# Setup zero fill of the unused sample rows in the query and value caches, moved between engines in phase A

A Trainium2 kernel in raw Bass, reviewed for correctness before it was run.

## The reference

~~~python
import jax, jax.numpy as jnp
from jax import lax
import numpy as np
D_MODEL = 1024
BATCH = 1
SEQ = 1024
DEPTH = 1
DEC_BATCH = 1
DEC_SEQ = 64
PAST_LEN = 128
CHUNK = 64
D_MIX = D_MODEL
D_ATTN = D_MIX // 2
D_CONV = D_MIX - D_ATTN
HEAD_DIM = 64
N_HEADS = D_ATTN // HEAD_DIM
CONV_WIDTH = 31
CONV_STATE = CONV_WIDTH - 1
Q_BLOCK = 128
PEER_HEADS = 8
PEER_NKEYS = 128
PEER_EXPERTS = PEER_NKEYS * PEER_NKEYS
PEER_QDIM = 256
PEER_HALF = PEER_QDIM // 2
PEER_TOPK = 16
PEER_TOK_BLOCK = 128
D_IN_PROJ = 3 * D_ATTN + N_HEADS + 2 * D_CONV
RMS_EPS = 1e-6
LN_EPS = 1e-5
kernel_name = 'hymba_conformer_fox_peer_stream_step'
def rms_norm(x, g):
    xf = x.astype(jnp.float32)
    y = xf * lax.rsqrt(jnp.mean(xf * xf, axis=-1, keepdims=True) + RMS_EPS)
    return (y * g.astype(jnp.float32)).astype(x.dtype)
def layer_norm(x, g, b):
    xf = x.astype(jnp.float32)
    mu = jnp.mean(xf, axis=-1, keepdims=True)
    xc = xf - mu
    var = jnp.mean(xc * xc, axis=-1, keepdims=True)
    y = xc * lax.rsqrt(var + LN_EPS) * g.astype(jnp.float32) + b.astype(jnp.float32)
    return y.astype(x.dtype)
def fox_attention(q, k, v, logf, k_past, v_past, logf_past):
    B, T, H, Dh = q.shape
    P = k_past.shape[1]
    L = P + T
    k_all = jnp.concatenate([k_past, k], axis=1).astype(jnp.float32)
    v_all = jnp.concatenate([v_past, v], axis=1).astype(jnp.float32)
    c_all = jnp.cumsum(jnp.concatenate([logf_past, logf], axis=1).astype(jnp.float32), axis=1)
    c_k = jnp.transpose(c_all, (0, 2, 1))
    key_pos = jnp.arange(L)
    qb = Q_BLOCK if T % Q_BLOCK == 0 else T
    nb = T // qb
    scale = HEAD_DIM ** -0.5
    q_blocks = jnp.transpose((q.astype(jnp.float32) * scale).reshape(B, nb, qb, H, Dh), (1, 0, 2, 3, 4))
    cq_blocks = jnp.transpose(c_all[:, P:].reshape(B, nb, qb, H), (1, 0, 3, 2))
    qpos_blocks = (P + jnp.arange(T)).reshape(nb, qb)
    def one_block(args):
        q_blk, cq, qpos = args
        s = jnp.einsum('bqhd,bkhd->bhqk', q_blk, k_all)
        s = s + cq[..., :, None] - c_k[:, :, None, :]
        s = jnp.where(key_pos[None, None, None, :] <= qpos[None, None, :, None], s, -jnp.inf)
        p = jax.nn.softmax(s, axis=-1)
        return jnp.einsum('bhqk,bkhd->bqhd', p, v_all)
    o = lax.map(one_block, (q_blocks, cq_blocks, qpos_blocks))
    return jnp.transpose(o, (1, 0, 2, 3, 4)).reshape(B, T, H * Dh).astype(q.dtype)
def conv_module(a, gate, conv_past, w_dw, b_dw, ln_g, ln_b):
    u = a * jax.nn.sigmoid(gate)
    u_full = jnp.concatenate([conv_past.astype(u.dtype), u], axis=1)
    y = lax.conv_general_dilated(u_full, w_dw[:, None, :].astype(u.dtype), window_strides=(1,),
                                 padding='VALID', dimension_numbers=('NWC', 'WIO', 'NWC'),
                                 feature_group_count=u.shape[-1])
    y = layer_norm(y + b_dw, ln_g, ln_b)
    return jax.nn.silu(y), u_full[:, -CONV_STATE:]
def peer_ffn(x, w_pq, sub_keys, u_emb, v_emb):
    B, T, D = x.shape
    n = B * T
    pad = (-n) % PEER_TOK_BLOCK
    xt = jnp.pad(x.reshape(n, D), ((0, pad), (0, 0)))
    nb = xt.shape[0] // PEER_TOK_BLOCK
    keys = sub_keys.astype(jnp.float32)
    def block(xb):
        t = xb.shape[0]
        q = (xb @ w_pq).astype(jnp.float32).reshape(t, PEER_HEADS, 2, PEER_HALF)
        s = jnp.einsum('thpd,phkd->thpk', q, keys)
        top_s, top_i = lax.top_k(s, PEER_TOPK)
        cand_s = (top_s[:, :, 0, :, None] + top_s[:, :, 1, None, :]).reshape(t, PEER_HEADS, PEER_TOPK * PEER_TOPK)
        cand_i = (top_i[:, :, 0, :, None] * PEER_NKEYS + top_i[:, :, 1, None, :]).reshape(t, PEER_HEADS, PEER_TOPK * PEER_TOPK)
        best_s, best_j = lax.top_k(cand_s, PEER_TOPK)
        expert = jnp.take_along_axis(cand_i, best_j, axis=-1)
        g = jax.nn.softmax(best_s, axis=-1)
        h = jnp.einsum('td,thkd->thk', xb, u_emb[expert])
        act = (g * jax.nn.gelu(h.astype(jnp.float32), approximate=False)).astype(xb.dtype)
        return jnp.einsum('thk,thkd->td', act, v_emb[expert])
    out = lax.map(block, xt.reshape(nb, PEER_TOK_BLOCK, D))
    return out.reshape(nb * PEER_TOK_BLOCK, D)[:n].reshape(B, T, D)
def hybrid_layer(x, k_past, v_past, logf_past, conv_past, g_mix, w_in, b_f, w_dw, b_dw, ln_g, ln_b,
                 w_out, g_ffn, w_pq, sub_keys, u_emb, v_emb):
    B, T, _ = x.shape
    h = rms_norm(x, g_mix)
    z = h @ w_in
    o1 = D_ATTN; o2 = 2 * D_ATTN; o3 = 3 * D_ATTN; o4 = o3 + N_HEADS; o5 = o4 + D_CONV
    q, k, v, f_logit, a, gate = jnp.split(z, [o1, o2, o3, o4, o5], axis=-1)
    q = q.reshape(B, T, N_HEADS, HEAD_DIM)
    k = k.reshape(B, T, N_HEADS, HEAD_DIM)
    v = v.reshape(B, T, N_HEADS, HEAD_DIM)
    logf = jax.nn.log_sigmoid((f_logit + b_f).astype(jnp.float32))
    attn = fox_attention(q, k, v, logf, k_past, v_past, logf_past)
    conv, conv_state = conv_module(a, gate, conv_past, w_dw, b_dw, ln_g, ln_b)
    x = x + jnp.concatenate([attn, conv], axis=-1) @ w_out
    x = x + peer_ffn(rms_norm(x, g_ffn), w_pq, sub_keys, u_emb, v_emb)
    return x, k, v, logf.astype(x.dtype), conv_state
def setup_inputs(seed: int = 0) -> dict:
    key = jax.random.key(seed)
    ks = jax.random.split(key, 24)
    f32 = jnp.float32
    nrm = lambda i, shape, s: jax.random.normal(ks[i], shape, f32) * s
    return {
        'x_prompt': nrm(0, (BATCH, SEQ, D_MODEL), 1.0),
        'x_sample': nrm(1, (DEC_BATCH, DEC_SEQ, D_MODEL), 1.0),
        'cache_k': nrm(2, (DEPTH, DEC_BATCH, PAST_LEN, N_HEADS, HEAD_DIM), 1.0),
        'cache_v': nrm(3, (DEPTH, DEC_BATCH, PAST_LEN, N_HEADS, HEAD_DIM), 1.0),
        'cache_logf': jax.nn.log_sigmoid(3.0 + nrm(4, (DEPTH, DEC_BATCH, PAST_LEN, N_HEADS), 0.5)),
        'state_conv': nrm(5, (DEPTH, DEC_BATCH, CONV_STATE, D_CONV), 0.5),
        'g_mix': 1.0 + nrm(6, (DEPTH, D_MODEL), 0.01),
        'w_in': nrm(7, (DEPTH, D_MODEL, D_IN_PROJ), D_MODEL ** -0.5),
        'b_f': 3.0 + nrm(8, (DEPTH, N_HEADS), 0.5),
        'w_dw': nrm(9, (DEPTH, CONV_WIDTH, D_CONV), CONV_WIDTH ** -0.5),
        'b_dw': nrm(10, (DEPTH, D_CONV), 0.01),
        'ln_g': 1.0 + nrm(11, (DEPTH, D_CONV), 0.01),
        'ln_b': nrm(12, (DEPTH, D_CONV), 0.01),
        'w_out': nrm(13, (DEPTH, D_MIX, D_MODEL), D_MIX ** -0.5),
        'g_ffn': 1.0 + nrm(14, (DEPTH, D_MODEL), 0.01),
        'w_pq': nrm(15, (DEPTH, D_MODEL, PEER_HEADS * PEER_QDIM), D_MODEL ** -0.5),
        'sub_keys': nrm(16, (DEPTH, 2, PEER_HEADS, PEER_NKEYS, PEER_HALF), PEER_HALF ** -0.5),
        'u_emb': nrm(17, (DEPTH, PEER_EXPERTS, D_MODEL), D_MODEL ** -0.5),
        'v_emb': nrm(18, (DEPTH, PEER_EXPERTS, D_MODEL), PEER_HEADS ** -0.5),
        'g_final': 1.0 + nrm(19, (D_MODEL,), 0.01),
    }
def reference(x_prompt, x_sample, cache_k, cache_v, cache_logf, state_conv, g_mix, w_in, b_f, w_dw, b_dw,
              ln_g, ln_b, w_out, g_ffn, w_pq, sub_keys, u_emb, v_emb, g_final):
    xp, xs = x_prompt, x_sample
    bp = xp.shape[0]
    kp_l, vp_l, fp_l, cp_l, ks_l, vs_l, fs_l, cs_l = [], [], [], [], [], [], [], []
    for l in range(DEPTH):
        w = (g_mix[l], w_in[l], b_f[l], w_dw[l], b_dw[l], ln_g[l], ln_b[l], w_out[l], g_ffn[l],
             w_pq[l], sub_keys[l], u_emb[l], v_emb[l])
        empty_kv = jnp.zeros((bp, 0, N_HEADS, HEAD_DIM), xp.dtype)
        empty_f = jnp.zeros((bp, 0, N_HEADS), jnp.float32)
        zero_conv = jnp.zeros((bp, CONV_STATE, D_CONV), xp.dtype)
        xp, kp, vp, fp, cp = hybrid_layer(xp, empty_kv, empty_kv, empty_f, zero_conv, *w)
        xs, ks_, vs_, fs_, cs_ = hybrid_layer(xs, cache_k[l], cache_v[l], cache_logf[l], state_conv[l], *w)
        kp_l.append(kp); vp_l.append(vp); fp_l.append(fp); cp_l.append(cp)
        ks_l.append(ks_); vs_l.append(vs_); fs_l.append(fs_); cs_l.append(cs_)
    y_prompt = rms_norm(xp, g_final)
    y_sample = rms_norm(xs, g_final)
    return (y_prompt, y_sample,
            jnp.stack(kp_l), jnp.stack(vp_l), jnp.stack(fp_l), jnp.stack(cp_l),
            jnp.stack(ks_l), jnp.stack(vs_l), jnp.stack(fs_l), jnp.stack(cs_l))
_drawn_inputs = setup_inputs
def setup_inputs(seed=0):
    import zlib
    import numpy as np
    out = dict(_drawn_inputs(seed))
    spreads = {}
    factors = {'cache_logf': 178.624,
     'g_mix': 4.077,
     'b_dw': 11.899,
     'ln_g': 25.58,
     'ln_b': 26.133,
     'g_ffn': 17.059,
     'g_final': 181.68,
     'cache_k': 3.908,
     'cache_v': 3.18}
    for name, (base, spread) in spreads.items():
        noise = np.random.default_rng([zlib.crc32(name.encode()), seed]).standard_normal(out[name].shape)
        drawn = base * np.exp(spread * noise) if base else spread * noise
        out[name] = __import__('jax').numpy.asarray(drawn.astype(out[name].dtype))
    for name, factor in factors.items():
        out[name] = (out[name] * factor).astype(out[name].dtype)
    return out
~~~

## The kernel before

This version failed with a data race:

~~~text
RaceCondition: Serialization hazard (Pool instruction with Q7 core 4 writing SBUF partitions 64-79 then Pool instruction with Q7 core 0 writing SBUF partitions 64-79): the earlier instruction is Pool instruction #12 and engine Pool is only synchronized with Pool instructions through #11 when the current instruction issues; two Q7 cores both reading, or both writing, the same 16 SBUF partitions at the same time can corrupt data and hang the Pool engine (seen on trn2 hardware). Make the Pool engine wait for the earlier instruction's completion before it issues the current one.
Earlier instruction:
I-143 :  PL TensorScalarAffineSelect out=[dt.float32@w_out_sb_set+5376:[[8192, 128], [1, 128]]] in=[R[Pool_val_1065353216_144], dt.float32@w_out_sb_set+5376:[[8192, 128], [1, 128]]] base=-127 pattern=[[0, 128]] channel_multiplier=1 compare_op=AluOpType.not_equal fill_value=nan  update:S[consts_a]++1
Current instruction:
I-146 :  PL Memset out=[dt.float32@queries_set+299008:[[4608, 64], [1, 512]]] mode=Const constant=0 
~~~

Parts that the change does not touch are left out, as marked.

~~~python
from contextlib import ExitStack
import numpy as np
import concourse.bass as bass
from concourse import mybir
F32 = mybir.dt.float32
U32 = mybir.dt.uint32
ALU = mybir.AluOpType
ACT = mybir.ActivationFunctionType
AX = mybir.AxisListType
P = 128
BANK = 512
MASKED = -1e30
RMS_EPS = 1e-6
LN_EPS = 1e-5
LEAST = -87.0
class Named:
    pass
class Chain:
    def __init__(self, eng, sem, base=0, held=None):
        self.eng, self.sem, self.base, self.n, self.held = eng, sem, base, 0, held
    def wait(self, sem, value):
        self.eng.wait_ge(sem, value)
        if self.held is not None:
            self.eng.sem_inc(self.held, 1)
    def link(self, ins):
        ins.then_inc(self.sem, 1)
        self.n += 1
# ... lines 28 to 36 left out
def sizes(x_prompt, x_sample, cache_k, w_in, w_dw, w_pq, sub_keys, uv_emb):
# ... lines 38 to 47 left out
    s.NB = s.T // P
    s.SAMPLE_KB = s.NB + 1
    s.NKB = s.NB + 2
    s.PH = sub_keys.shape[2]
# ... lines 52 to 57 left out
def build(nc, x_prompt, x_sample, cache_k, cache_v, cache_logf, state_conv, g_mix, w_in, b_f, w_dw, b_dw,
# ... lines 59 to 68 left out
    d.x1 = nc.dram_tensor("x1_rows", (P, s.D), F32, kind="Internal").ap()
    d.xn2 = nc.dram_tensor("xn2_rows", (P, s.D), F32, kind="Internal").ap()
    d.catT = nc.dram_tensor("cat_turned", (s.NB + 1, P, s.DCH, P), F32, kind="Internal").ap()
    with ExitStack() as ctx:
        g = Named()
        g.ident = ctx.enter_context(nc.sbuf_tensor("ident", [P, P], F32))
        g.neg_half = ctx.enter_context(nc.sbuf_tensor("neg_half", [P, 1], F32))
        g.w_out = ctx.enter_context(nc.sbuf_tensor("w_out_sb", [P, s.DCH, s.D], F32))
        g.ps = ctx.enter_context(nc.psum_tensor("ps", [P, 8, BANK], F32))
# ... lines 78 to 82 left out
def caches(nc, s, ctx):
    c = Named()
    def sb(name, shape):
        return ctx.enter_context(nc.sbuf_tensor(name, shape, F32))
    c.keysT = sb("keysT", [s.HD + 1, s.H, s.NKB * P])
    c.values = sb("values", [P, s.NKB, s.DA])
    c.queries = sb("queries", [P, s.NB + 1, s.DA])
    c.convT = sb("convT", [P, s.CCH, (s.NB + 1) * P])
    c.cum = sb("cum", [P, s.NB + 1, s.H])
# ... lines 92 to 97 left out
def phase_a(nc, s, d, g, c):
    with ExitStack() as ctx:
        def sb(name, shape):
            return ctx.enter_context(nc.sbuf_tensor(name, shape, F32))
        def sem(name):
            return ctx.enter_context(nc.semaphore(name))
        COLS = {}
# ... lines 105 to 108 left out
        ORDER = ("gate", "a", "f", "k", "q", "v")
        NPROJ = len(ORDER)
        HALO = s.TAPS - 1
        NVEC = s.DCH + 3 * s.CCH
# ... lines 113 to 126 left out
        V_HIGH = s.DCH - 2
# ... lines 128 to 169 left out
        ln_ready = sem("ln_ready")
        logf_ready = sem("logf_ready")
        cum_psum = sem("cum_psum")
        cum_ready = sem("cum_ready")
        kaug_ready = sem("kaug_ready")
        q_ready = sem("q_ready_a")
        k_ready = sem("k_ready")
        v_ready = sem("v_ready")
        kT_psum = sem("kT_psum")
        kT_ready = sem("kT_ready")
        k_stored = sem("k_stored")
        v_stored = sem("v_stored")
        misc_stored = sem("misc_stored")
        act_chain, dve_chain, pool_chain = sem("act_chain_a"), sem("dve_chain_a"), sem("pool_chain_a")
        pool_held = sem("pool_held_a")
        ps = g.ps
        BLOCKS = s.NB + 1
        HB, GATE, A_, F_, Q_, K_, V_ = 0, 2, 3, 4, 5, 6, 7
        PARTS = [(slice(x * s.TS, (x + 1) * s.TS), slice(x * (BANK // 2), (x + 1) * (BANK // 2))) for x in range(2)]
        assert s.DA == s.DC == BANK
        BANK_OF = {"gate": GATE, "a": A_, "f": F_, "q": Q_, "k": K_, "v": V_}
        KTB, UTB = 2, 0
        PAST = 1
        block = ctx.enter_context(nc.Block())
        @block.sync
        def _(sp):
            sp.dma_start(x[:, :], d.x_prompt[0, 0:P, :]).then_inc(x_here, 16)
            sp.dma_start(vecs[0:s.DCH, :], d.g_mix[0].rearrange("(c p) -> c p", p=P)).then_inc(small_here, 16)
            for i, v in enumerate((d.b_dw, d.ln_g, d.ln_b)):
                lo = s.DCH + i * s.CCH
                sp.dma_start(vecs[lo:lo + s.CCH, :], v[0].rearrange("(c p) -> c p", p=P)).then_inc(small_here, 16)
            sp.dma_start(taps[:, :], d.w_dw[0]).then_inc(small_here, 16)
            sp.dma_start(state[:, :], d.state_conv[0, 0]).then_inc(small_here, 16)
            sp.dma_start(bf[:, :], d.b_f[0].partition_broadcast(P)).then_inc(small_here, 16)
            sp.dma_start(k_aug[:, :, 0:s.HD], d.cache_k[0, 0]).then_inc(past_here, 16)
            sp.dma_start(logf_past[:, :], d.cache_logf[0, 0]).then_inc(past_here, 16)
            sp.dma_start(c.values[:, s.NB, :], d.cache_v[0, 0].rearrange("t h e -> t (h e)")).then_inc(past_here, 16)
            w_rows = d.w_in[0].rearrange("(c p) n -> p c n", p=P)
            for name in ORDER:
                lo, width = COLS[name]
                if name == "v":
                    sp.dma_start(w_v[:, :, :], w_rows[:, 0:V_HIGH, lo:lo + width]).then_inc(w_here[name], 16)
                    sp.dma_start(w_v_low, w_rows[:, V_HIGH:s.DCH, lo:lo + width]).then_inc(w_here[name], 16)
                else:
                    to = lo - s.DA if lo > COLS["v"][0] else lo
                    sp.dma_start(w_in[:, :, to:to + width], w_rows[:, :, lo:lo + width]).then_inc(w_here[name], 16)
            def stores(b, kb, k_out, v_out, rows):
                sp.wait_ge(k_ready, b + 2)
                sp.dma_start(k_out, k_aug[0:rows, :, 0:s.HD]).then_inc(k_stored, 16)
                sp.wait_ge(v_ready, b + 2)
                sp.dma_start(v_out, c.values[0:rows, kb, :]).then_inc(v_stored, 16)
            def prompt_stores(b):
                if isinstance(b, int):
                    v = c.values[:, b, :]
                else:
                    v = c.values[:, bass.ds(b, 1), :].rearrange("p a n -> p (a n)")
                sp.wait_ge(k_ready, b + 2)
                sp.dma_start(k_rows[bass.ds(b * P, P)], k_aug[:, :, 0:s.HD]).then_inc(k_stored, 16)
                sp.wait_ge(v_ready, b + 2)
                sp.dma_start(v_rows[bass.ds(b * P, P), :], v).then_inc(v_stored, 16)
            sp.sem_inc(k_stored, 16)
            k_rows = d.k_prompt[0, 0]
            v_rows = d.v_prompt[0, 0].rearrange("t h e -> t (h e)")
            with sp.Fori(0, s.NB - 1) as b:
                sp.wait_ge(xn_ready, b + 1)
                sp.dma_start(x[:, :], d.x_prompt[0, bass.ds((b + 1) * P, P), :]).then_inc(x_here, 16)
                prompt_stores(b)
            sp.wait_ge(xn_ready, s.NB)
            sp.dma_start(x[0:s.TS, :], d.x_sample[0]).then_inc(x_here, 16)
            prompt_stores(s.NB - 1)
            sp.wait_ge(u_ready, 1 + s.NB)
            sp.dma_start(d.conv_prompt[0, 0], u[P - HALO:P, :]).then_inc(misc_stored, 16)
            stores(s.NB, s.SAMPLE_KB, d.k_sample[0, 0], d.v_sample[0, 0].rearrange("t h e -> t (h e)"), s.TS)
            sp.wait_ge(u_ready, 1 + BLOCKS)
            for rows, cols in PARTS:
                sp.dma_start(d.conv_sample[0, 0][:, cols], u[rows.stop - HALO:rows.stop, cols]).then_inc(misc_stored, 16)
            sp.wait_ge(logf_ready, 1 + 2 * BLOCKS)
            sp.dma_start(d.logf_prompt[0, 0].rearrange("(b p) h -> p b h", p=P), logfs[:, 0:s.NB, :]).then_inc(misc_stored, 16)
            sp.dma_start(d.logf_sample[0, 0], logfs[0:s.TS, s.NB, :]).then_inc(misc_stored, 16)
            sp.wait_ge(k_stored, 16 * (1 + BLOCKS))
            sp.wait_ge(v_stored, 16 * BLOCKS)
            sp.wait_ge(misc_stored, 80)
        @block.gpsimd
        def _(pool):
            chain = Chain(pool, pool_chain, held=pool_held)
            chain.link(nc.gpsimd.memset(g.ident[:, :], 0.0))
            nc.gpsimd.affine_select(out=g.ident[:, :], in_=g.ident[:, :], compare_op=ALU.not_equal, fill=1.0,
                                    base=0, pattern=[[-1, P]], channel_multiplier=1).then_inc(consts, 1)
            nc.gpsimd.memset(g.neg_half[:, :], -0.5)
            chain.link(nc.gpsimd.memset(upto[:, :], 1.0))
            nc.gpsimd.affine_select(out=upto[:, :], in_=upto[:, :], compare_op=ALU.is_ge, fill=0.0,
                                    base=0, pattern=[[1, P]], channel_multiplier=-1).then_inc(consts, 1)
            chain.link(nc.gpsimd.memset(last_row[:, :], 0.0))
            nc.gpsimd.affine_select(out=last_row[:, :], in_=last_row[:, :], compare_op=ALU.not_equal, fill=1.0,
                                    base=1 - P, pattern=[[0, P]], channel_multiplier=1).then_inc(consts, 1)
            for t in (c.queries[s.TS:P, s.NB, :], c.values[s.TS:P, s.SAMPLE_KB, :]):
                nc.gpsimd.memset(t, 0.0)
            pool.wait_ge(past_here, 48)
            pool.wait_ge(cum_ready, 1)
            nc.gpsimd.tensor_scalar(k_aug[:, :, s.HD], cum_past[:, :], -1.0, None, ALU.mult).then_inc(kaug_ready, 1)
            SETUP_LINKS = chain.n
            LINKS = 3
            def rms_scale(b):
                chain.wait(ms_ready, b + 1)
                nc.gpsimd.tensor_tensor(out=rstd[:, :], in0=ms[:, :], in1=g.neg_half[:, :], op=ALU.pow).then_inc(rstd_ready, 1)
            def log_forget(b, blk):
                chain.wait(ez_ready, b + 1)
                chain.link(nc.gpsimd.tensor_scalar(pz[:, 0, :], ez[:, :], 1.0, -1.0, ALU.add, ALU.add))
                nc.gpsimd.tensor_tensor(out=pz[:, 1, :], in0=ez[:, :], in1=pz[:, 0, :], op=ALU.subtract)
                chain.wait(ln_ready, b + 1)
                chain.link(nc.gpsimd.tensor_scalar(pz[:, 3, :], z[:, :], 0.0, None, ALU.min))
                chain.link(nc.gpsimd.tensor_tensor(out=pz[:, 2, :], in0=ln[:, :], in1=pz[:, 1, :], op=ALU.add))
                chain.wait(cum_psum, b + 1)
                nc.gpsimd.tensor_tensor(out=logf[:, :], in0=pz[:, 3, :], in1=pz[:, 2, :], op=ALU.subtract).then_inc(logf_ready, 1)
                chain.wait(logf_ready, 2 * b + 2)
                nc.gpsimd.tensor_copy(blk(logfs), logf[:, :]).then_inc(logf_ready, 1)
            pool.sem_inc(logf_ready, 1)
            rms_scale(0)
            with pool.Fori(0, s.NB) as b:
                chain.at(SETUP_LINKS + b * LINKS)
                blk = lambda t: t[:, bass.ds(b, 1), :].rearrange("p a n -> p (a n)")
                rms_scale(b + 1)
                log_forget(b, blk)
                assert chain.n == LINKS
            chain.at(SETUP_LINKS + s.NB * LINKS)
            log_forget(s.NB, lambda t: t[:, s.NB, :])
        @block.scalar
        def _(act):
            chain = Chain(act, act_chain)
            act.wait_ge(setup_psum, 3)
            nc.scalar.copy(c.tapsT[:, :, :], ps[:, Q_, 0:s.CCH * s.TAPS].rearrange("p (c j) -> p c j", c=s.CCH)).then_inc(setup_sb, 1)
            nc.scalar.copy(c.vecT[:, :], ps[:, K_, 0:NVEC]).then_inc(setup_sb, 1)
            nc.scalar.copy(stateT[:, :, :], ps[:, V_, 0:s.CCH * HALO].rearrange("p (c j) -> p c j", c=s.CCH)).then_inc(setup_sb, 1)
            act.wait_ge(cum_psum, 1)
            nc.scalar.copy(cum_past[:, :], ps[:, F_, s.H:2 * s.H]).then_inc(cum_ready, 1)
            def keys_out(kcount, kb):
                act.wait_ge(kT_psum, kcount)
                for i in range(2):
                    src = ps[0:s.HD + 1, KTB + i, :].rearrange("p (h t) -> p h t", t=P)
                    ins = nc.scalar.copy(c.keysT[:, 4 * i:4 * i + 4, bass.ds(kb * P, P)], src)
                ins.then_inc(kT_ready, 1)
            def row_scale(b):
                act.wait_ge(x_here, 16 * (b + 1))
                chain.link(nc.scalar.activation(xn[:, :], x[:, :], ACT.Square, accum_out=ss[:, :]))
                nc.scalar.activation(ms[:, :], ss[:, :], ACT.Copy, bias=RMS_EPS, scale=1.0 / s.D).then_inc(ms_ready, 1)
            def normed(b):
                act.wait_ge(rstd_ready, b + 1)
                nc.scalar.mul(xn[:, :], x[:, :], rstd[:, 0:1]).then_inc(xn_ready, 1)
            def each(b, op, dst, src):
                if not isinstance(b, int):
                    return op(dst, src)
                for rows, cols in PARTS:
                    ins = op(dst[0:s.TS, cols], src[rows, cols])
                return ins
            def iteration(b, kb, q_dst, v_dst, cum_dst, prepare_next):
                act.wait_ge(setup_sb, 2)
                for i in range(s.DCH):
                    if i % 4 == 0:
                        act.wait_ge(hT_psum, 2 * b + i // 4 + 1)
                    nc.scalar.mul(hT[:, i, :], ps[:, HB + i // 4, (i % 4) * P:(i % 4 + 1) * P], c.g_mix[:, i:i + 1]).then_inc(hT_ready, 1)
                if prepare_next:
                    row_scale(b + 1)
                act.wait_ge(proj_psum, NPROJ * b + 1)
                act.wait_ge(u_ready, b + 1)
                if isinstance(b, int):
                    for rows, cols in PARTS:
                        ins = nc.scalar.activation(sig[rows, cols], ps[rows, GATE, cols], ACT.Sigmoid)
                else:
                    ins = nc.scalar.activation(sig[:, :], ps[:, GATE, :], ACT.Sigmoid)
                ins.then_inc(sig_ready, 1)
                if prepare_next:
                    normed(b + 1)
                act.wait_ge(z_ready, b + 1)
                act.wait_ge(logf_ready, 2 * b + 1)
                chain.link(nc.scalar.activation(az[:, :], z[:, :], ACT.Abs))
                nc.scalar.activation(ez[:, :], az[:, :], ACT.Exp, scale=-1.0).then_inc(ez_ready, 1)
                act.wait_ge(ez_ready, b + 1)
                nc.scalar.activation(ln[:, :], ez[:, :], ACT.Ln, bias=1.0).then_inc(ln_ready, 1)
                act.wait_ge(proj_psum, NPROJ * b + 4)
                act.wait_ge(kT_psum, PAST + b)
                act.wait_ge(k_stored, 16 * b + 16)
                if isinstance(b, int):
                    for x, (rows, cols) in enumerate(PARTS):
                        heads = slice(x * (s.H // 2), (x + 1) * (s.H // 2))
                        ins = nc.scalar.copy(k_aug[0:s.TS, heads, 0:s.HD], ps[rows, K_, cols].rearrange("p (h e) -> p h e", e=s.HD))
                else:
                    ins = nc.scalar.copy(k_aug[:, :, 0:s.HD], ps[:, K_, :].rearrange("p (h e) -> p h e", e=s.HD))
                ins.then_inc(k_ready, 1)
                act.wait_ge(cum_psum, PAST + b + 1)
                nc.scalar.mul(k_aug[:, :, s.HD], ps[:, F_, s.H:2 * s.H], -1.0).then_inc(kaug_ready, 1)
                nc.scalar.copy(cum[:, :], ps[:, F_, s.H:2 * s.H]).then_inc(cum_ready, 1)
                nc.scalar.copy(cum_dst, ps[:, F_, s.H:2 * s.H])
                act.wait_ge(proj_psum, NPROJ * b + 5)
                each(b, lambda dst, src: nc.scalar.mul(dst, src, s.HD ** -0.5), q_dst, ps[:, Q_, :]).then_inc(q_ready, 1)
                keys_out(PAST + b + 1, kb)
                act.wait_ge(proj_psum, NPROJ * b + 6)
                each(b, nc.scalar.copy, v_dst, ps[:, V_, :]).then_inc(v_ready, 1)
            keys_out(PAST, s.NB)
            for free in (q_ready, k_ready, v_ready):
                act.sem_inc(free, 1)
            row_scale(0)
            normed(0)
            SETUP_LINKS, LINKS = chain.n, 2
            with act.Fori(0, s.NB) as b:
                chain.at(SETUP_LINKS + b * LINKS)
                iteration(b, b, c.queries[:, bass.ds(b, 1), :].rearrange("p a n -> p (a n)"),
                          c.values[:, bass.ds(b, 1), :].rearrange("p a n -> p (a n)"),
                          c.cum[:, bass.ds(b, 1), :].rearrange("p a n -> p (a n)"), True)
                assert chain.n == LINKS
            chain.at(SETUP_LINKS + s.NB * LINKS)
            iteration(s.NB, s.SAMPLE_KB, c.queries[:, s.NB, :], c.values[:, s.SAMPLE_KB, :], c.cum[:, s.NB, :], False)
        @block.tensor
        def _(pe):
            pe.wait_ge(consts, 3)
            pe.wait_ge(small_here, 16 * 7)
            for i in range(s.CCH):
                pe.transpose(ps[:, Q_, i * s.TAPS:(i + 1) * s.TAPS], taps[:, i * P:(i + 1) * P], g.ident[0:s.TAPS, 0:s.TAPS])
            pe.transpose(ps[:, K_, 0:NVEC], vecs[:, :], g.ident[0:NVEC, 0:NVEC])
            for i in range(s.CCH):
                ins = pe.transpose(ps[:, V_, i * HALO:(i + 1) * HALO], state[:, i * P:(i + 1) * P], g.ident[0:HALO, 0:HALO])
            ins.then_inc(setup_psum, 3)
            pe.wait_ge(past_here, 48)
            pe.matmul(ps[:, F_, s.H:2 * s.H], upto[:, :], logf_past[:, :], start=True, stop=True).then_inc(cum_psum, 1)
            def keys_in(kcount):
                pe.wait_ge(kaug_ready, kcount)
                for h in range(s.H):
                    ins = pe.transpose(ps[0:s.HD + 1, KTB + h // 4, (h % 4) * P:(h % 4 + 1) * P], k_aug[:, h, :], g.ident[:, :])
                ins.then_inc(kT_psum, 1)
            def iteration(b, cum_before):
                pe.wait_ge(uT_ready, b + 1)
                pe.wait_ge(xn_ready, b + 1)
                for i in range(s.DCH):
                    ins = pe.transpose(ps[:, HB + i // 4, (i % 4) * P:(i % 4 + 1) * P], xn[:, i * P:(i + 1) * P], g.ident[:, :])
                    if i % 4 == 3:
                        ins.then_inc(hT_psum, 1)
                for name in ORDER:
                    width = COLS[name][1]
                    pe.wait_ge(w_here[name], 32 if name == "v" else 16)
                    if name == "gate":
                        pe.wait_ge(kT_ready, PAST + b)
                    if name == "f":
                        pe.wait_ge(cum_ready, PAST + b)
                    if name == "q":
                        pe.wait_ge(q_ready, b + 1)
                    if name == "k":
                        pe.wait_ge(k_ready, b + 1)
                    if name == "v":
                        pe.wait_ge(v_ready, b + 1)
                    for i in range(s.DCH):
                        if name == "gate":
                            pe.wait_ge(hT_ready, s.DCH * b + i + 1)
                        if name == "v" and i == 0:
                            pe.wait_ge(logf_ready, 2 * b + 2)
                            pe.matmul(ps[:, F_, s.H:2 * s.H], upto[:, :], logf[:, :], start=True, stop=False)
                            pe.matmul(ps[:, F_, s.H:2 * s.H], last_row[:, :], cum_before, start=False, stop=True).then_inc(cum_psum, 1)
                        if name == "v" and i == s.DCH // 2:
                            keys_in(PAST + b + 1)
                        if isinstance(b, int) and name != "f":
                            for rows, cols in PARTS:
                                ins = pe.matmul(ps[rows, BANK_OF[name], cols], hT[:, i, 0:s.TS], weights_of(name, i)[:, cols],
                                                start=(i == 0), stop=(i == s.DCH - 1))
                        else:
                            ins = pe.matmul(ps[:, BANK_OF[name], 0:width], hT[:, i, :], weights_of(name, i),
                                            start=(i == 0), stop=(i == s.DCH - 1))
                    ins.then_inc(proj_psum, 1)
                    if name == "k":
                        pe.wait_ge(u_ready, b + 2)
                        for i in range(s.CCH):
                            if isinstance(b, int):
                                rows = PARTS[i // (s.CCH // 2)][0]
                                ins = pe.transpose(ps[:, UTB, i * P:i * P + s.TS], u[rows, i * P:(i + 1) * P], g.ident[rows, rows])
                            else:
                                ins = pe.transpose(ps[:, UTB, i * P:(i + 1) * P], u[:, i * P:(i + 1) * P], g.ident[:, :])
                        ins.then_inc(uT_psum, 1)
            keys_in(PAST)
            with pe.Fori(0, s.NB) as b:
                iteration(b, cum[:, :])
            iteration(s.NB, cum_past[:, :])
        @block.vector
        def _(dve):
            chain = Chain(dve, dve_chain)
            chain.link(nc.vector.memset(cum[:, :], 0.0))
            chain.link(nc.vector.memset(uT[:, :, 0:HALO], 0.0))
            chain.link(nc.vector.memset(c.convT[:, :, s.NB * P + s.TS:], 0.0))
            dve.wait_ge(setup_sb, 3)
            def gated(b, rows, dst):
                dve.wait_ge(proj_psum, NPROJ * b + 2)
                dve.wait_ge(sig_ready, b + 1)
                if isinstance(b, int):
                    for part, cols in PARTS:
                        ins = nc.vector.tensor_tensor(out=u[part, cols], in0=ps[part, A_, cols], in1=sig[part, cols], op=ALU.mult)
                else:
                    ins = nc.vector.tensor_tensor(out=u[:, :], in0=ps[:, A_, :], in1=sig[:, :], op=ALU.mult)
                ins.then_inc(u_ready, 1)
                dve.wait_ge(proj_psum, NPROJ * b + 3)
                nc.vector.tensor_tensor(out=z[:, :], in0=ps[:, F_, 0:s.H], in1=bf[:, :], op=ALU.add).then_inc(z_ready, 1)
                dve.wait_ge(uT_psum, b + 1)
                nc.vector.tensor_copy(dst, ps[:, UTB, :].rearrange("p (c t) -> p c t", t=P)[:, :, 0:rows]).then_inc(uT_ready, 1)
            def convolved(b, y_of):
                dve.wait_ge(uT_ready, b + 2)
                for j in range(s.TAPS):
                    for i in range(s.CCH):
                        src, dst = uT[:, i, j:j + P], y_of(i)
                        if j == 0:
                            ins = nc.vector.tensor_scalar(dst, src, c.tapsT[:, i, 0:1], c.b_dw[:, i:i + 1], ALU.mult, ALU.add)
                        else:
                            dve.wait_ge(dve_chain, chain.base + chain.n - s.CCH + 1)
                            ins = nc.vector.scalar_tensor_tensor(out=dst, in0=src, scalar=c.tapsT[:, i, j:j + 1], in1=dst,
                                                                 op0=ALU.mult, op1=ALU.add)
                        ins.then_inc(dve_chain, 1)
                        chain.n += 1
                dve.wait_ge(dve_chain, chain.base + chain.n)
                chain.link(nc.vector.tensor_copy(uT[:, :, 0:HALO], uT[:, :, P:P + HALO]))
            for free in (u_ready, uT_ready):
                dve.sem_inc(free, 1)
            SETUP_LINKS, LINKS = chain.n, s.TAPS * s.CCH + 1
            with dve.Fori(0, s.NB) as b:
                chain.at(SETUP_LINKS + b * LINKS)
                gated(b, P, uT[:, :, HALO:HALO + P])
                convolved(b, lambda i: c.convT[:, i, bass.ds(b * P, P)])
                assert chain.n == LINKS
            nc.vector.tensor_copy(c.uT[:, :, 0:HALO], stateT[:, :, :])
            dve.wait_ge(misc_stored, 16)
            gated(s.NB, s.TS, c.uT[:, :, HALO:])
def phase_b(nc, s, d, g, c):
    with ExitStack() as ctx:
        def sb(name, shape):
            return ctx.enter_context(nc.sbuf_tensor(name, shape, F32))
        def sem(name):
            return ctx.enter_context(nc.semaphore(name))
        HALF = BANK // P
        assert s.CCH == 4 and s.DA == BANK and s.H == 8
        w_out = g.w_out
        mask = sb("mask", [P, P])
        qT = sb("qT_b", [s.HD + 1, 2, s.H, P])
        scores = sb("scores", [P, 4 * BANK])
        probs = sb("probs", [P, 4 * BANK])
        probsT = sb("probsT", [P, 4, 2 * BANK])
        top = sb("row_max", [P, s.H])
        ntop = sb("neg_row_max", [P, s.H])
        rs = sb("row_sum", [P, s.H])
        rinv = sb("row_sum_inv", [P, s.H])
        stats = sb("ln_stats", [P, 6])
        mv = sb("ln_mv", [P, 2])
        var = sb("ln_var", [P, 1])
        lnr = sb("ln_rstd", [P, 1])
        z = sb("z_b", [P, s.DC])
        gate = sb("silu_gate", [P, s.CCH, P])
        yn = sb("yn_b", [P, s.CCH, P])
        catT = sb("catT", [P, 2, s.DCH, P])
        x1 = sb("x1_b", [P, s.D])
        xn = sb("xn_b", [P, s.D])
        gf = sb("g_ffn_rows", [P, s.D])
        rms = sb("rms_b", [P, 3])
        tapped = sb("tapped", [P, s.CCH, s.TS])
        w_here, x_here, gf_here = sem("w_here_b"), sem("x_here_b"), sem("gf_here")
        ones_ready, zeros_ready, mask_ready = sem("ones_ready"), sem("zeros_ready"), sem("mask_ready")
        qT_psum, qT_ready = sem("qT_psum"), sem("qT_ready")
        s_psum, top_ready, p_ready, pn_ready = sem("s_psum"), sem("top_ready"), sem("p_ready"), sem("pn_ready")
        pT_psum, pTa_ready, pTd_ready, pv_psum = sem("pT_psum"), sem("pTa_ready"), sem("pTd_ready"), sem("pv_psum")
        y_psum, mv_ready, lnr_ready, z_ready = sem("y_psum"), sem("mv_ready"), sem("lnr_ready"), sem("z_ready_b")
        zT_psum, yn_ready, held_ready, gate_ready, conv_ready = (
            sem("zT_psum"), sem("yn_ready"), sem("held_ready"), sem("gate_ready"), sem("conv_ready"))
        oT_ready, cat_stored = sem("oT_ready"), [sem(f"cat_stored{i}") for i in range(2)]
        x1_psum, x1_ready, ss_ready, rms_ready, xn_ready = (
            sem("x1_psum"), sem("x1_ready"), sem("ss_ready"), sem("rms_ready_b"), sem("xn_ready_b"))
        x1_stored, xn_stored = sem("x1_stored"), sem("xn_stored")
        dve_chain, pool_chain = sem("dve_chain_b"), sem("pool_chain_b")
        taps_done = sem("taps_done")
        TAPS_A_BLOCK = s.TAPS // (s.NB - 1) + 1
        ps = g.ps
        S_, PT_, O_, T_ = 0, 4, 6, 7
        H = s.H
        BLOCKS = s.NB + 1
        HEADS = H * BLOCKS
        flat_scores = ps[:, S_:S_ + 4, :].rearrange("p a n -> p (a n)")
        flat_turned = ps[:, PT_:PT_ + 2, :].rearrange("p a n -> p (a n)")
        def keys_of(n):
            b = n // H
            return (b + 1, 0) if b < s.NB else (2, s.NB)
# ... lines 550 to 591 left out
        def _(pool):
            chain = Chain(pool, pool_chain)
            def tap(j):
                y = c.convT[:, :, s.NB * P:s.NB * P + s.TS]
                chain.link(nc.gpsimd.tensor_tensor(out=tapped[:, :, :], in0=c.uT[:, :, j:j + s.TS],
                                                   in1=c.tapsT[:, :, j:j + 1].broadcast_to([P, s.CCH, s.TS]), op=ALU.mult))
                before = c.b_dw.unsqueeze(2).broadcast_to([P, s.CCH, s.TS]) if j == 0 else y
                ins = nc.gpsimd.tensor_tensor(out=y, in0=tapped[:, :, :], in1=before, op=ALU.add)
                if j + 1 < s.TAPS:
                    chain.link(ins)
                else:
                    ins.then_inc(taps_done, 1)
# ... lines 604 to 606 left out
            for b in range(BLOCKS):
                pool.wait_ge(mv_ready, b + 1)
                chain.link(nc.gpsimd.tensor_scalar(var[:, :], mv[:, 1:2], LN_EPS, None, ALU.add))
                nc.gpsimd.tensor_tensor(out=lnr[:, :], in0=var[:, :], in1=g.neg_half[:, :], op=ALU.pow).then_inc(lnr_ready, 1)
                if b == 3:
                    pool.wait_ge(ss_ready, 1)
                    chain.link(nc.gpsimd.tensor_scalar(rms[:, 1:2], rms[:, 0:1], 1.0 / s.D, RMS_EPS, ALU.mult, ALU.add))
                    nc.gpsimd.tensor_tensor(out=rms[:, 2:3], in0=rms[:, 1:2], in1=g.neg_half[:, :], op=ALU.pow).then_inc(rms_ready, 1)
                if b < s.NB:
# ... lines 616 to 618 left out
        def _(pe):
            def turn_queries(b, i):
                for h in range(4 * i, 4 * i + 4):
                    ins = pe.transpose(ps[0:s.HD, T_, (h % 4) * P:(h % 4 + 1) * P],
                                       c.queries[:, b, h * s.HD:(h + 1) * s.HD], g.ident[:, :])
                ins.then_inc(qT_psum, 1)
            def scores_of(n):
# ... lines 626 to 650 left out
            def weigh_values(n):
# ... lines 652 to 655 left out
                for i in range(nkb):
                    for m in (n, n + 1):
                        h, low = m % H, (m % 2) * s.HD
                        ins = pe.matmul(ps[low:low + s.HD, O_, (h // 2) * P:(h // 2 + 1) * P],
                                        c.values[:, kb0 + i, h * s.HD:(h + 1) * s.HD],
                                        probsT[:, m % 4, i * P:(i + 1) * P],
                                        start=(i == 0), stop=(i == nkb - 1))
# ... lines 663 to 778 left out
        def _(dve):
            chain = Chain(dve, dve_chain)
            def row_max(n):
# ... lines 782 to 784 left out
                if heads_before(n, units):
                    dve.wait_ge(p_ready, heads_before(n, units))
                chain.link(nc.vector.tensor_scalar(scores[:, at(n):at(n) + width], flat_scores[:, at(n):at(n) + width],
                                                   c.cum[:, b, h:h + 1], None, ALU.add, ALU.max, accum_out=top[:, h:h + 1]))
                nc.vector.tensor_scalar(ntop[:, h:h + 1], top[:, h:h + 1], -1.0, None, ALU.mult).then_inc(top_ready, 1)
            def norm_probs(n):
                width, h = keys_of(n)[0] * P, n % H
                dve.wait_ge(p_ready, n + 1)
                chain.link(nc.vector.reciprocal(rinv[:, h:h + 1], rs[:, h:h + 1]))
                nc.vector.tensor_scalar(probs[:, at(n):at(n) + width], probs[:, at(n):at(n) + width], rinv[:, h:h + 1], None,
                                        ALU.mult).then_inc(pn_ready, 1)
# ... lines 796 to 810 left out
            def inverse_gate(b):
                dve.wait_ge(gate_ready, b + 1)
                chain.link(nc.vector.tensor_scalar(gate[:, :, :], gate[:, :, :], 1.0, None, ALU.add))
                chain.link(nc.vector.reciprocal(gate[:, :, :], gate[:, :, :]))
            def silu(b):
                if b >= 2:
# ... lines 817 to 826 left out
            for n in range(HEADS):
# ... lines 828 to 845 left out
                if h == conv_at(b, 3):
                    dve.wait_ge(y_psum, b + 1)
                    chain.link(nc.vector.bn_stats(stats[:, :], ps[:, T_, :]))
                    nc.vector.bn_aggr(mv[:, :], stats[:, :]).then_inc(mv_ready, 1)
                if h == conv_at(b, 4):
# ... lines 851 to 863 left out
def phase_c(nc, s, d, g):
    with ExitStack() as ctx:
        def sb(name, shape, dt=F32):
            return ctx.enter_context(nc.sbuf_tensor(name, shape, dt))
        def sem(name):
            return ctx.enter_context(nc.semaphore(name))
        K, PH = s.K, s.PH
        RING = 8
        DIAGS = 8
        GROUP = 2
        NGROUPS = K // GROUP
        PAIR = 2 * s.HALF
        NEG = -3.0e38
        PROMPT = s.NB * PH
        HEADS = PROMPT + PH // 2
        LAST = PROMPT + PH
# ... lines 880 to 945 left out
        Q_, S_, XT_ = 4, 5, 6
        BLOCKS = s.NB + 1
# ... lines 948 to 958 left out
        FIRST_ROUTED = 4
        HALVES = (slice(0, s.TS), slice(s.TS, P))
# ... lines 961 to 1249 left out
        def _(dve):
# ... lines 1251 to 1341 left out
            UPPER = slice(s.TS, P)
# ... lines 1343 to 1349 left out
            def add_residual(b, half):
# ... lines 1351 to 1354 left out
                for x in range(2):
# ... lines 1356 to 1360 left out
                    elif b == s.NB:
                        sums.link(ins)
            def add_crossed(b):
                r = P if b < s.NB else s.TS
                dve.wait_ge(crossed_out, 2 * (b + 1))
                dve.wait_ge(sum_used, 2 * (b + 1))
                if b == s.NB:
                    sums.link(nc.vector.tensor_tensor(out=x1[0:r, b % 2, :], in0=x1[0:r, b % 2, :], in1=xn[0:r, 1, :], op=ALU.add))
                sums.link(nc.vector.tensor_tensor(out=x1[0:r, b % 2, :], in0=x1[0:r, b % 2, :],
                                                  in1=xn[0:r, b % 2, :], op=ALU.add))
            def mean_square(b):
# ... lines 1372 to 1459 left out
INPUTS = ["x_prompt", "x_sample", "cache_k", "cache_v", "cache_logf", "state_conv", "g_mix", "w_in", "b_f", "w_dw",
          "b_dw", "ln_g", "ln_b", "w_out", "g_ffn", "w_pq", "sub_keys", "uv_emb", "g_final"]
def kernel(**inputs):
# ... lines 1463 to 1468 left out
    for name in INPUTS:
        a = np.ascontiguousarray(laid[name])
        arrays["in_" + name] = a
        args.append(nc.dram_tensor("in_" + name, a.shape, mybir.dt.from_np(a.dtype), kind="ExternalInput").ap())
# ... lines 1473 to 1478 left out
    for i, shape in enumerate(outs):
        args.append(nc.dram_tensor(f"out_{i}", shape, F32, kind="ExternalOutput").ap())
# ... lines 1481 to 1484 left out
~~~

## The change

The sample block has 64 tokens, so partitions 64–127 of its slots in `c.queries` and `c.values` must hold finite zeros before phase B reads whole 128-partition blocks. The change takes these two fills off the Pool engine, where they followed a 128-partition `affine_select` with no wait between. It issues them on the Vector engine at setup, linked into `dve_chain` behind the other setup memsets. The loop's chain base is taken from `chain.n`, so the counts adjust themselves.

~~~diff
--- before.py
+++ after.py
@@ -261,10 +261,8 @@
                                     base=0, pattern=[[1, P]], channel_multiplier=-1).then_inc(consts, 1)
             chain.link(nc.gpsimd.memset(last_row[:, :], 0.0))
             nc.gpsimd.affine_select(out=last_row[:, :], in_=last_row[:, :], compare_op=ALU.not_equal, fill=1.0,
                                     base=1 - P, pattern=[[0, P]], channel_multiplier=1).then_inc(consts, 1)
-            for t in (c.queries[s.TS:P, s.NB, :], c.values[s.TS:P, s.SAMPLE_KB, :]):
-                nc.gpsimd.memset(t, 0.0)
             pool.wait_ge(past_here, 48)
             pool.wait_ge(cum_ready, 1)
             nc.gpsimd.tensor_scalar(k_aug[:, :, s.HD], cum_past[:, :], -1.0, None, ALU.mult).then_inc(kaug_ready, 1)
             SETUP_LINKS = chain.n
@@ -450,8 +448,10 @@
             chain = Chain(dve, dve_chain)
             chain.link(nc.vector.memset(cum[:, :], 0.0))
             chain.link(nc.vector.memset(uT[:, :, 0:HALO], 0.0))
             chain.link(nc.vector.memset(c.convT[:, :, s.NB * P + s.TS:], 0.0))
+            for t in (c.queries[s.TS:P, s.NB, :], c.values[s.TS:P, s.SAMPLE_KB, :]):
+                chain.link(nc.vector.memset(t, 0.0))
             dve.wait_ge(setup_sb, 3)
             def gated(b, rows, dst):
                 dve.wait_ge(proj_psum, NPROJ * b + 2)
                 dve.wait_ge(sig_ready, b + 1)
~~~

## The check

The check is the build for the chip, then a run in the instruction-level simulator with its race detector on. The run must end, and the outputs must be finite and agree with the reference within bounds. The ways it can end:

A. it passes
B. a data race: two accesses to the same memory (SBUF, PSUM or DRAM) that nothing orders, a PSUM bank conflict among them
C. a semaphore race: a wait that different increments can meet, or an increment or clear that is not ordered with a wait and can change what the wait sees
D. deadlock or hang: instructions wait on each other for ever, whether the build finds the cycle, the simulator stops, or the run times out
E. NaN or inf turns up in an output or on the way
F. wrong values: finite, but they differ from the reference by more than the check allows
G. a read of memory that was never written or still holds another tile's data, or an access out of bounds
H. the build refuses the kernel: no space, an operand or instruction that the hardware rules do not allow, or a check of the builder such as low-precision accumulation
I. the chip stops the program with an error

## The review, before the run

**The reported hazard.** The failing pair was the last `affine_select` on `last_row` (128 partitions) followed by a memset starting at partition 64. The tool message puts partitions 64–79 under Q7 core 4 for the first and core 0 for the second. With the memsets gone, the next Pool operation is the `tensor_scalar` into `k_aug[:, :, s.HD]`. It covers all 128 partitions, and every other Pool operation shown in phase A does too. The core split therefore no longer changes. Pool's `SETUP_LINKS` stays at 3, because the removed memsets were never linked.

**The new writes.** From the message, a row of `queries` is 4608 elements, so NB = 8 and TS = 64. DVE writes `queries[64:128, 8, :]` and `values[64:128, 9, :]`.
- In the sample trip ACT writes these blocks only through `dst[0:s.TS, cols]`, which is partitions 0–63.
- Prompt trips write blocks 0–7.
- The cache load writes `c.values[:, s.NB, :]`, which is block 8. All of these are disjoint from the memsets.
- Even if dynamic blocks were treated as whole tensors, ACT waits on `u_ready`. DVE raises it only after its setup.
- The readers are the query transposes and `weigh_values` in phase B, after phase A's `nc.Block()` ends.
- The rows are still zeroed, so no unwritten-memory read appears.

**Chain counts.** `SETUP_LINKS` on DVE becomes 5 instead of 3. `chain.at(SETUP_LINKS + b * LINKS)` with LINKS = 31·4 + 1 = 125 follows it. The wait inside `convolved` is relative to `chain.base`. No other shown engine waits on `dve_chain`. The part of `Chain` holding `at` is hidden, but its use here is unchanged.

**Operand rules.** A memset has no inputs, so the two-input quadrant hazard cannot arise. Start partition 64 with 64 rows is an ordinary range.

**Aliasing.** Phase A overlays scratch on `w_out` (`last_row` shows up at `w_out_sb_set+5376`). `w_v_low` is a view whose home is hidden. It cannot sensibly sit in `queries`, since ACT rewrites every block. A size estimate fits it inside `w_out`.

**Other semaphores in phase A.**
- `small_here` gets 7 DMAs for a wait of 112.
- `past_here` gets 3 DMAs for 48.
- `misc_stored` ends at 80. DVE's wait for 16 can only be met by the prompt store, since the next store needs `u_ready` ≥ 10.
- `k_stored` reaches 16·10, and `logf_ready` reaches 1 + 2·9. No cycle was found among SP, DVE, PE and ACT in the sample trip.

**Sample path.** The earlier run stopped before this code, so it deserves suspicion. The projections put two column tiles in one bank, at partitions 0–63 and 64–127. These are different quadrants, so each `start` clears only its own bits. `k_aug`, `sig`, `u` and the two `conv_sample` stores use matching rows and columns.

**Least trusted place.** The sample transposes `pe.transpose(ps[:, UTB, i * P:i * P + s.TS], u[rows, ...], g.ident[rows, rows])` take rows 0–63 for i = 0, 1 and rows 64–127 for i = 2, 3. All four write all 128 partitions of bank 0, with no wait between i = 1 and i = 2. The Trainium skill's page "PSUM — Partial Sum Buffer" says writes from different row tiles into one bank and quadrant at once can collide on the chip. The columns are disjoint, so a byte-level race check is silent. Only a bank-conflict check on Tensor Engine row tiles would object, and nothing shown establishes that the simulator has one. Hidden Pool work in phase C on half-partition slices is the second doubt.

**Numerics.** The values written are the same zeros as before.

Chances: A 0.59, B 0.23, C 0.03, D 0.03, E 0.02, F 0.04, G 0.02, H 0.03, I 0.01.

Forecast: A

## The result

The version failed with a data race.

~~~text
PsumBankConflict: PSUM bank conflict (core 0): PE WRITE(ps) and the earlier PE WRITE(ps) both use PSUM bank 0, partitions 0-31, and nothing orders them: the earlier instruction is PE instruction #644 and engine PE is only synchronized with PE instructions through #618. PSUM collision: two Tensor Engine matmuls from different row tiles (stationary operands at SBUF partitions 0 and 64, tiling mode 64x128) write the same PSUM bank quadrant (partitions 0-127 and 0-127) without ordering. The PE array runs different row tiles of one tiling mode concurrently; on trn2 this is NRT error 1004 (PSUM_COLLISION) at 4 or more fp32 columns per matmul and silently wrong sums at 1-2 columns. Order the two with a semaphore wait, or put them on different banks. (neuron-cc's scheduler fences such pairs, in a pass concourse does not run; Tile serializes the accesses to each PSUM bank.)
Prior Instruction I-622 :  PE Matmult out=[dt.float32@ps_set+128:[[4096, 128], [1, 64]]] in=[dt.float32@ident_set:[[128, 64], [1, 64]], dt.float32@w_out_sb_set+3712:[[8192, 64], [1, 128]]] start_tensor_calc=True stop_tensor_calc=True is_transpose=True tile_size=(64, 128) tile_position=(0, 0) 
Current Instruction I-623 :  PE Matmult out=[dt.float32@ps_set+256:[[4096, 128], [1, 64]]] in=[dt.float32@ident_set+8256:[[128, 64], [1, 64]], dt.float32@w_out_sb_set+528128:[[8192, 64], [1, 128]]] start_tensor_calc=True stop_tensor_calc=True is_transpose=True tile_size=(64, 128) tile_position=(64, 0) 
~~~

## The repair

A later version passed the same check. Against the failing version:

~~~diff
--- before.py
+++ after.py
@@ -428,20 +428,20 @@
                                                 start=(i == 0), stop=(i == s.DCH - 1))
                         else:
                             ins = pe.matmul(ps[:, BANK_OF[name], 0:width], hT[:, i, :], weights_of(name, i),
                                             start=(i == 0), stop=(i == s.DCH - 1))
                     ins.then_inc(proj_psum, 1)
                     if name == "k":
                         pe.wait_ge(u_ready, b + 2)
                         for i in range(s.CCH):
                             if isinstance(b, int):
-                                rows = PARTS[i // (s.CCH // 2)][0]
-                                ins = pe.transpose(ps[:, UTB, i * P:i * P + s.TS], u[rows, i * P:(i + 1) * P], g.ident[rows, rows])
+                                rows = PARTS[2 * i // s.CCH][0]
+                                ins = pe.transpose(ps[:, UTB + 2 * i // s.CCH, i * P:i * P + s.TS], u[rows, i * P:(i + 1) * P], g.ident[rows, rows])
                             else:
                                 ins = pe.transpose(ps[:, UTB, i * P:(i + 1) * P], u[:, i * P:(i + 1) * P], g.ident[:, :])
                         ins.then_inc(uT_psum, 1)
             keys_in(PAST)
             with pe.Fori(0, s.NB) as b:
                 iteration(b, cum[:, :])
             iteration(s.NB, cum_past[:, :])
         @block.vector
         def _(dve):
@@ -458,19 +458,26 @@
                 if isinstance(b, int):
                     for part, cols in PARTS:
                         ins = nc.vector.tensor_tensor(out=u[part, cols], in0=ps[part, A_, cols], in1=sig[part, cols], op=ALU.mult)
                 else:
                     ins = nc.vector.tensor_tensor(out=u[:, :], in0=ps[:, A_, :], in1=sig[:, :], op=ALU.mult)
                 ins.then_inc(u_ready, 1)
                 dve.wait_ge(proj_psum, NPROJ * b + 3)
                 nc.vector.tensor_tensor(out=z[:, :], in0=ps[:, F_, 0:s.H], in1=bf[:, :], op=ALU.add).then_inc(z_ready, 1)
                 dve.wait_ge(uT_psum, b + 1)
-                nc.vector.tensor_copy(dst, ps[:, UTB, :].rearrange("p (c t) -> p c t", t=P)[:, :, 0:rows]).then_inc(uT_ready, 1)
+                if isinstance(b, int):
+                    for x in range(2):
+                        chunks = slice(x * (s.CCH // 2), (x + 1) * (s.CCH // 2))
+                        ins = nc.vector.tensor_copy(dst[:, chunks, :],
+                                                    ps[:, UTB + x, :].rearrange("p (c t) -> p c t", t=P)[:, chunks, 0:rows])
+                else:
+                    ins = nc.vector.tensor_copy(dst, ps[:, UTB, :].rearrange("p (c t) -> p c t", t=P))
+                ins.then_inc(uT_ready, 1)
             def convolved(b, y_of):
                 dve.wait_ge(uT_ready, b + 2)
                 for j in range(s.TAPS):
                     for i in range(s.CCH):
                         src, dst = uT[:, i, j:j + P], y_of(i)
                         if j == 0:
                             ins = nc.vector.tensor_scalar(dst, src, c.tapsT[:, i, 0:1], c.b_dw[:, i:i + 1], ALU.mult, ALU.add)
                         else:
                             dve.wait_ge(dve_chain, chain.base + chain.n - s.CCH + 1)
~~~

## Which parts matter

Each of these was run through the same check:

- only the part of the repair at lines 437 to 438 (from `rows = PARTS[i // (s.CCH // 2)][0]`) of the failing version: gave wrong values ("output 0 (1, 1024, 1024): relative error 5.365e-06 (under 2e-2 is asked for); farthest at (0, 877, 491): 166.0705108642578 for 166.08978271484375 / output 1 (1, 64, 1024): relative error 9.882e-01 (under 2e-2 is asked for); farthest at (0, 24, 545): -534.6079711914062 for 277.7029724121094 / output 2 (1, 1, 1024, 8, 64): relative error 3.925e-07 (under 2e-2 is asked for); farthest at (0, 0, 524, 2, 54): -16.088321685791016 for -16.088306427001953")
- only the part of the repair at lines 467 to 467 (from `nc.vector.tensor_copy(dst, ps[:, UTB, :].rearrange("p (c t) -> p c t",`) of the failing version: failed with a data race, as before

## Why

**Lines at fault.** The fault is in the sample branch of the Tensor Engine's `iteration`, which the change under review does not touch:

`rows = PARTS[i // (s.CCH // 2)][0]`
`ins = pe.transpose(ps[:, UTB, i * P:i * P + s.TS], u[rows, i * P:(i + 1) * P], g.ident[rows, rows])`

With `s.CCH` = 4 and `s.TS` = 64, `rows` is 0–63 for i = 0, 1 and 64–127 for i = 2, 3. All four transposes write all 128 partitions of bank `UTB` = 0. There is no wait inside this loop; the only wait, on `u_ready`, stands before it.

**Matching the message.** The prior instruction writes `ps_set+128` from `w_out_sb_set+3712`, with `ident_set+0`. The current one writes `ps_set+256` from `w_out_sb_set+528128`, with `ident_set+8256`. Since 528128 = 64·8192 + 3840 and 3840 = 3712 + 128, the second operand starts at partition 64, one chunk further on. Since 8256 = 64·128 + 64, its identity slice is `g.ident[64:128, 64:128]`. The outputs start at columns 128 and 256 and have 64 columns, so the pair is i = 1 and i = 2. Only the branch for an integer `b` writes 64 columns, so this is the sample trip, `iteration(s.NB, ...)`.

Each transpose uses 64 array rows: tile position (0, 0) for i = 1 and (64, 0) for i = 2, in tiling mode 64x128. The message says the array runs different row tiles of one mode concurrently. Both write bank 0 in every quadrant. Disjoint columns do not help, because the conflict is judged by bank and quadrant. Program order on the Tensor Engine is not accepted as ordering: the prior instruction is #644 and the engine is synchronized only through #618.

Prompt trips are free of this. Their transposes read `u[:, ...]` on 128 partitions, so all share one row tile. The sample projections contract over 128 partitions and split by output partitions, into different quadrants.

**Why it appears now.** The version before stopped at a Pool hazard during setup. Moving the two memsets removed that stop, and the run reached the sample trip. The moved memsets are not part of the fault: the repair leaves them where they are and passes.

**What the repair does.** `UTB + 2 * i // s.CCH` gives bank 0 for i = 0, 1 and bank 1 for i = 2, 3, so each bank receives one row tile. This is a real cure: the two tiles no longer share a bank. Bank 1 is free by then. It held the second half of the `xn` transposes, and the gate projection has already waited on `hT_ready` up to `s.DCH * b + 8`.

The Vector Engine lines must follow, because chunks 2 and 3 now lie in bank 1. With the transpose lines alone there was no race, but output 1, the sample output, had relative error 9.882e-01, while outputs 0 and 2 stayed at rounding level. By the code, the old copy then takes chunks 2 and 3 from columns of bank 0 that still hold this trip's `xn` transposes, which are finite. With the Vector Engine line alone the race remained. So the transpose lines remove the fault and the copy lines keep the result right.

The new index `2 * i // s.CCH` for `rows` equals the old one. Dropping `[:, :, 0:rows]` in the prompt branch changes nothing, because `rows` is `P` there.

**Not settled.** A semaphore wait between i = 1 and i = 2 with both halves left in bank 0 is what the message also offers; it was not run. The check reports missing order, so it does not show that the two writes would overlap in time.

## On a chip

It can do harm on trn2. The tool message and the Trainium skill's "PSUM — Partial Sum Buffer" page both state that unordered writes from different row tiles of one tiling mode into one bank and quadrant raise error 1004 from four fp32 columns per matmul, and these transposes write 64. This kernel was not run on a chip.

## The review in hindsight

The review found the exact place. It named the transposes for i = 0, 1 and i = 2, 3, the shared bank 0, all 128 partitions and "no wait between i = 1 and i = 2". It ranked this least trusted and then forecast a pass.

The step that went wrong is: "The columns are disjoint, so a byte-level race check is silent. Only a bank-conflict check on Tensor Engine row tiles would object, and nothing shown establishes that the simulator has one." The first of these sentences holds for a check that compares bytes alone, and the forecast was weighed as if the detector were one. The printed check counts PSUM bank conflicts among data races, and the skill page it had just cited judges PSUM conflicts by bank and quadrant, not by address. The same page gives error 1004 at four or more columns for such a pair; here there are 64. No line of code had closed the suspicion, so B should have been the forecast.

Its reading of the moved memsets holds: the repaired version keeps them and passes.

## What to carry to other kernels

When Tensor Engine operands are sliced on partitions, write down the row tile (the operand's start partition and partition count) and the output bank and partitions of each instruction. Two different row tiles of one tiling mode writing the same bank and quadrant need a wait or an explicit drain between them, or different banks; disjoint columns and program order are not enough. When a half moves to another bank, check that the earlier use of that bank is ordered before it, and move its reader too: with the writer alone moved, the race went away and the sample output was wrong. A change that clears an early stop lets code run that was never checked, so review that code as if it were new.
